# A change to a kernel

A Trainium2 kernel in Tile. Each change is traced through the code before it is run; then its result is given, and at the end why.

## The inputs

From the reference program:

~~~python
D_MODEL = 1024
BATCH = 1
SEQ = 512
DEPTH = 2
HEAD_DIM = 128
RET_HEADS = D_MODEL // (2 * HEAD_DIM)
RET_DK = HEAD_DIM
RET_DV = HEAD_DIM
HGRN_HEADS = D_MODEL // (2 * HEAD_DIM)
HGRN_DK = HEAD_DIM
HGRN_DV = HEAD_DIM
RET_WIDTH = RET_HEADS * RET_DV
HGRN_WIDTH = HGRN_HEADS * HGRN_DV
MIX_WIDTH = RET_WIDTH + HGRN_WIDTH
RET_QK_W = RET_HEADS * RET_DK
HGRN_QK_W = HGRN_HEADS * HGRN_DK
SPLIT_SIZES = (RET_QK_W, RET_QK_W, RET_WIDTH, RET_WIDTH,
               HGRN_QK_W, HGRN_QK_W, HGRN_WIDTH, HGRN_WIDTH)
IN_COLS = sum(SPLIT_SIZES)
D_FF = 2816
CONV_WIDTH = 3
CHUNK = 64
ROPE_BASE = 10000.0
EPS = 1e-6
N_MOD = 6
PLE_DIM = 256
HEAD_DIM_2 = 64
N_Q_HEADS = 16
N_KV_HEADS = 4
Q_PER_KV = N_Q_HEADS // N_KV_HEADS
WINDOW = 128
BLOCK = 128
ROPE_THETA = 10000.0
ATT_Q = N_Q_HEADS * HEAD_DIM_2
ATT_KV = N_KV_HEADS * HEAD_DIM_2
RW_HEADS = 16
RW_HEAD = 64
RW_DIM = RW_HEADS * RW_HEAD
DECAY_RANK = 64
ICLR_RANK = 64
GATE_RANK = 160
FFN_DIM = 2816
CONV_W = 3
def setup_inputs(seed=0):
    out = dict(first_inputs(seed))
    for name, value in second_inputs(seed + 1).items():
        if name != "x":
            out[name + "_2"] = value
    return out
def setup_inputs(seed=0):
    import zlib
    import numpy as np
    out = dict(_drawn_inputs(seed))
    spreads = {}
    factors = {'ret_norm_w': 6.259,
     'hgrn_norm_w': 5.295,
     'hgrn_lb_logits': 8.0,
     'norm2_w': 2.92,
     'conv_b': 8.0,
     'att_sinks_2': 4.739,
     'rw_gn_b_2': 4.947,
     'conv_b_2': 4.929}
    for name, (base, spread) in spreads.items():
        noise = np.random.default_rng([zlib.crc32(name.encode()), seed]).standard_normal(out[name].shape)
        drawn = base * np.exp(spread * noise) if base else spread * noise
        out[name] = __import__('jax').numpy.asarray(drawn.astype(out[name].dtype))
    for name, factor in factors.items():
        out[name] = (out[name] * factor).astype(out[name].dtype)
    return out
~~~

## The kernel

This version passes the check below. Parts that the changes do not touch are left out, as marked.

~~~python
# ... lines 1 to 4 stand in the diff
import concourse.tile as tile
from concourse import mybir
F32 = mybir.dt.float32
F32R = mybir.dt.float32r
I32 = mybir.dt.int32
U8 = mybir.dt.uint8
AF = mybir.ActivationFunctionType
ALU = mybir.AluOpType
AX = mybir.AxisListType
MUL, ADD, SUB, MAX = ALU.mult, ALU.add, ALU.subtract, ALU.max
P = 128
S = 512
D = 1024
KD = D // P
NF = 22
EPS = 1e-6
def _panels(w):
    k, m = w.shape
    return np.ascontiguousarray(w.reshape(k // P, P, m // P, P).transpose(2, 1, 0, 3))
def _fm(x):
    return np.ascontiguousarray(x.T.reshape(-1, P, x.shape[0]).transpose(1, 0, 2))
def _col(v):
    v = np.asarray(v).reshape(-1)
    if v.size % P:
        v = np.concatenate([v, np.zeros(P - v.size % P, v.dtype)])
    return v.reshape(-1, P).T
def _rows(w):
    k, m = w.shape
    return np.ascontiguousarray(w.reshape(k // P, P, m))
def _constants():
# ... lines 35 to 44 left out
    mm, tt = i[:, None], i[None, :]
    lv, masks = {}, []
    for h in (1, 2, 4, 8, 16, 32, 64):
        mid = (tt // (2 * h)) * 2 * h + h
        right = (tt // h) % 2 == 1
        lv[h] = np.where(right, (mm >= mid) & (mm <= tt), (mm > tt) & (mm < mid))
        sb, tb_ = mm // h, tt // h
        masks.append((sb % 2 == 0) & (tb_ == sb + 1))
    suf, pre = mm > tt, mm <= tt
    c["exps1"] = np.concatenate([lv[1], lv[2], lv[4], lv[8], lv[16], lv[32], lv[64], suf, lv[16], lv[32], lv[64], pre], axis=1).astype(np.float32)
    half = 32
# ... lines 56 to 79 left out
class Vec:
    def __init__(self):
        self.cols, self.idx, self.n = [], {}, 0
    def add(self, name, v):
        self.addc(name, _col(v))
    def addc(self, name, c):
        self.idx[name] = self.n
        self.cols.append(c)
        self.n += c.shape[1]
def pack(inp):
# ... lines 90 to 93 left out
    for l in range(2):
# ... lines 95 to 99 left out
        for n in ("w_out", "w_gate", "w_val", "w_down"):
            a[f"{n}{l}"] = _panels(f(n)[l])
        for n in ("ret_norm_w", "hgrn_norm_w", "norm1_w", "norm2_w", "ada_b", "conv_w", "conv_b", "hgrn_lb_logits"):
            v.add(f"{n}{l}", f(n)[l])
    v.add("final_norm_w", f("final_norm_w"))
    a["pos"] = np.ascontiguousarray(np.broadcast_to(f("positions_2"), (P, S)))
    for l in range(2):
        w = f("w_in_2")[l]
        a[f"q_win{l}"] = _panels(np.concatenate([w[:, :4864], w[:, 4896:]], axis=1))
        g = np.ascontiguousarray(w[:, 4864:4896].reshape(KD, P, 32).transpose(1, 0, 2))
# ... lines 110 to 112 left out
        lora = np.zeros((KD, P, 4, P), np.float32)
        cols = lambda m: m.reshape(m.shape[0], KD, P).transpose(1, 0, 2)
# ... lines 115 to 122 left out
        v.add(f"mu{l}", mu)
        for n in ("rw_a0", "rw_k_k", "rw_k_a", "rw_r_k", "norm_mix_pre", "norm_mix_post", "norm_ffn_pre", "norm_ffn_post", "norm_ple", "conv_w", "conv_b"):
            v.add(f"q_{n}{l}", f(n + "_2")[l])
# ... lines 126 to 129 left out
    a["vec"] = np.ascontiguousarray(np.concatenate(v.cols, axis=1))
    a.update(_constants())
    return a, v.idx
class Norm:
    def __init__(self, b):
        self.b, self.acc, self.begun = b, b.T("acc"), set()
    def add(self, x, cs):
        b, nc = self.b, self.b.nc
        n = cs.stop - cs.start
        if cs.start not in self.begun:
            nc.scalar.activation(self.acc[:, cs], x, AF.Square)
            self.begun.update(range(cs.start, cs.stop, S // 2))
        else:
            q = b.T("sq")[:, :n]
# ... lines 144 to 150 stand in the diff
            t = cs.start + j * P
            nc.tensor.matmul(p[:, j * w:j * w + w], self.acc[:, t:t + P], b.ones[:, :w], start=True, stop=True)
# ... lines 153 to 173 stand in the diff
        n = self.turn[kind, s] = self.turn.get((kind, s), -1) + 1
        return rings[n % len(rings)]
    def name(self, n):
        self.uid += 1
        return f"{n}{self.uid}"
# ... lines 179 to 192 stand in the diff
    def load_const(self, n, dt=F32):
        src = self.I[n]
        t = self.cp.tile(list(src.shape), dt, name="c_" + n)
        self.nc.sync.dma_start(t, src)
        return t
    def split(self, src, T=None):
        nc = self.nc
        sh = list(src.shape)
        T = T or self.T
        h, l = T("hi", F32R, sh), T("lo", F32R, sh)
        nc.scalar.activation(h, src, AF.Copy)
        nc.vector.tensor_tensor(out=l, in0=src, in1=h.bitcast(F32), op=SUB)
        return h, l
    def weights(self, ap):
# ... lines 207 to 213 stand in the diff
        return h, l
    def panel(self, ap):
        n = ap.shape[1]
        return [self.weights(ap[:, k:min(n, k + self.WK)]) for k in range(0, n, self.WK)]
    def mm_k(self, o, ws, acts, k, cs):
        nc = self.nc
        h, l = ws[k // self.WK]
        h, l = h[:, k % self.WK], l[:, k % self.WK]
        ah, al = [a[:, cs] for a in acts[k]]
        nc.tensor.matmul(o, h, ah, start=k == 0, stop=False)
        nc.tensor.matmul(o, h, al, start=False, stop=False)
        nc.tensor.matmul(o, l, ah, start=False, stop=k == len(acts) - 1)
    def mm3(self, o, panel, acts):
        ws = []
        for k in range(len(acts)):
            if k % self.WK == 0:
                ws.append(self.weights(panel[:, k:min(len(acts), k + self.WK)]))
            self.mm_k(o, ws, acts, k, slice(0, S))
    WK = 4
    HALVES = (slice(0, S // 2), slice(S // 2, S))
    def proj(self, panel, acts, bank=None):
        o = self.ps(bank)
        self.mm3(o, panel, acts)
        return o
    def tail(self, panels, acts, evac, after, n=3, m0=0):
# ... lines 239 to 245 stand in the diff
                    kept[m] = ws
# ... lines 247 to 271 stand in the diff
        o = [self.ps(t) for t in ("mm", "mm", "pa", "pa")]
        for k, (ah, al) in enumerate(acts):
            h, l = self.weights(panels[k])
            for tb in range(4):
                sl = slice(tb * P, tb * P + P)
                nc.tensor.matmul(o[tb], ah[:, sl], h, start=k == 0, stop=False)
                nc.tensor.matmul(o[tb], al[:, sl], h, start=False, stop=False)
                nc.tensor.matmul(o[tb], ah[:, sl], l, start=False, stop=k == KD - 1)
        return o
    def rsqrt(self, v):
        nc = self.nc
        sh = list(v.shape)
        i, y = self.small("ri", sh, I32), self.small("ry", sh)
        t = self.small("rt", sh)
        nc.vector.tensor_scalar(out=i, in0=v.bitcast(I32), scalar1=1, scalar2=None, op0=ALU.logical_shift_right)
        nc.vector.tensor_scalar(out=y.bitcast(I32), in0=i, scalar1=-1, scalar2=0x5F3759DF, op0=MUL, op1=ADD)
        for _ in range(3):
# ... lines 289 to 292 left out
    def norm(self):
        return Norm(self)
    def rms_bcast(self, xs):
        n = self.norm()
# ... lines 297 to 304 stand in the diff
        nc = self.nc
        h, l = H[k][0][:, cs], H[k][1][:, cs]
        if sh is None:
            nc.scalar.activation(h, t, AF.Copy)
            (nc.gpsimd if k % 2 else nc.vector).tensor_tensor(out=l, in0=t, in1=h.bitcast(F32), op=SUB)
        else:
            nc.scalar.activation(h, t, AF.Identity, bias=sh)
            nc.vector.scalar_tensor_tensor(out=l, in0=t, scalar=sh, in1=h.bitcast(F32), op0=ADD, op1=SUB)
    def put_norm(self, H, xs, w, b, cs, sh=None):
        n = cs.stop - cs.start
        for k, x in enumerate(xs):
            t = self.T("xn")[:, :n]
            self.nc.vector.scalar_tensor_tensor(out=t, in0=x[:, cs], scalar=w[:, k:k + 1], in1=b, op0=MUL, op1=MUL)
            self.put_split(H, t, cs, k, None if sh is None else sh[:, k:k + 1])
    def setup(self):
        nc = self.nc
        self.vt = self.cp.tile(list(self.I["vec"].shape), F32, name="vec")
        nc.sync.dma_start(self.vt, self.I["vec"])
        self._rest()
    def open_x(self):
        es = ExitStack()
        self.xp = es.enter_context(self.tc.tile_pool(name=self.name("x"), bufs=1))
        return es
    def load_x(self, src):
        nc = self.nc
        self.x = []
        for k in range(KD):
            t = self.xp.tile([P, S], F32, name=f"x{k}", tag=f"x{k}", bufs=1)
            nc.sync.dma_start(t, src[:, k] if src is self.I["x"] else src[k])
            self.x.append(t)
    def _rest(self):
        nc = self.nc
        self.ident = self.load_const("ident")
        self.ones = self.cp.tile([P, 32], F32, name="ones")
        nc.vector.memset(self.ones, 1.0)
    def ada(self, l, j):
        nc = self.nc
        raw = self.cp.tile([P, D], F32, name=self.name("ad"), tag="ad", bufs=2)
        nc.sync.dma_start(raw, self.I[f"ada{l}"][j])
        m = self.mods[l][j // 8][:, j % 8:j % 8 + 1]
        nc.vector.scalar_tensor_tensor(out=raw, in0=raw, scalar=1.0, in1=self.cact, op0=MUL, op1=MUL, accum_out=m)
        nc.vector.tensor_tensor(out=m, in0=m, in1=self.vec(f"ada_b{l}", j), op=ADD)
        if j // 8 in (1, 4):
            w = self.vec(f"norm{1 + j // 32}_w{l}", j % 8)
            nc.vector.scalar_tensor_tensor(out=m, in0=m, scalar=1.0, in1=w, op0=ADD, op1=MUL)
    def ada_next(self, n):
        for _ in range(min(n, len(self.todo))):
# ... lines 352 to 383 left out
        pt = self.ps("pb")
# ... lines 385 to 389 left out
    def U(self, n, dt=F32, shape=(P, S)):
        return self.cp.tile(list(shape), dt, name=self.name(n), tag="U", bufs=8)
    def retention(self, q, k, v, h):
        nc = self.nc
        p0, p1, p2 = self.ps("pb"), self.ps("pb"), self.ps("pb")
        where = [(p0, 0), (p1, 0), (p2, 0), (p1, 384)]
        sc = []
# ... lines 397 to 402 left out
        po = self.ps("pb")
# ... lines 404 to 417 left out
    def hgrn(self, gates, v, l, h):
# ... lines 419 to 422 left out
        pt = self.ps("pb")
# ... lines 424 to 435 left out
                p = self.ps("pb")
# ... lines 437 to 439 left out
        p = self.ps("pb")
# ... lines 441 to 456 left out
        for i in range(8):
# ... lines 458 to 466 left out
            p = self.ps("pb")
            for tb in range(4):
                sl = slice(tb * P, tb * P + P)
                nc.tensor.matmul(p[:, sl], a[:, sl], b[:, sl], start=True, stop=True)
            nc.vector.copy_predicated(pd3, self.lvmask[:, i:i + 1].to_broadcast([P, 4, P]), p.rearrange("p (b t) -> p b t", b=4))
        p = self.ps("pb")
# ... lines 473 to 477 left out
        p = self.ps("pb")
# ... lines 479 to 481 left out
        nc.scalar.activation(s2, p, AF.Copy)
        po = self.ps("pb")
        terms = [[(pd, 0, 0)], [(pd, 1, 1), (s1, 0, 0)], [(pd, 2, 2), (s2, 0, 0), (s2, 2, 1)], [(pd, 3, 3), (s1, 1, 2), (s2, 1, 0), (s2, 3, 1)]]
        for j, ts in enumerate(terms):
# ... lines 486 to 492 stand in the diff
        b = self.rms_bcast(self.x)
        bs = self.T("bs")
        nc.scalar.activation(bs, b, AF.Copy)
        H = self.new_H()
        win = self.I["win0"]
        banks = {16 + i: self.ps(t) for i, t in enumerate(("mm", "mm", "mm", "pa", "pa", "pb", "pb", "pb"))}
        for k in range(KD):
# ... lines 500 to 502 left out
            nc.vector.scalar_tensor_tensor(out=t, in0=self.x[k], scalar=mods[1][:, k:k + 1], in1=bs, op0=MUL, op1=MUL)
            self.put_split(H, t, slice(0, S), k, mods[0][:, k:k + 1])
            for i in range(0, 8, 4):
                ws = self.weights(win[16 + i:20 + i, :, k].rearrange("m p c -> p m c"))
                for j in range(4):
                    h, l = ws[0][:, j], ws[1][:, j]
                    o = banks[16 + i + j]
                    nc.tensor.matmul(o, h, H[k][0], start=k == 0, stop=False)
                    nc.tensor.matmul(o, h, H[k][1], start=False, stop=False)
                    nc.tensor.matmul(o, l, H[k][0], start=False, stop=k == KD - 1)
        return H, banks
    def mixer1(self, l, H, pre):
        nc = self.nc
        win = self.I[f"win{l}"]
        pj = lambda j: pre[j] if j in pre else self.proj(win[j], H)
        def vals(nm):
            out = []
            for p in self.proj_tok(self.I[f"{nm}{l}"], H):
                t = self.T("v")
                nc.scalar.activation(t, p, AF.Copy)
                out.append(t)
            return out
        gates = []
        for h in range(4):
            gates.append(self.hgrn_gates(pj(20 + h), pj(16 + h), l, h))
# ... lines 528 to 531 left out
        for h in range(4):
            po = self.hgrn(gates[h], hv, l, h)
            g = self.T("sg")
            nc.scalar.activation(g, pj(28 + h), AF.Silu)
            merged[4 + h] = self.head_out(po, self.vec(f"hgrn_norm_w{l}", h), g, self.U)
            rq.append(self.rotary(pj(h)))
            rk.append(self.rotary(pj(4 + h)))
            self.ada_next(3)
        rv = vals("rv")
        for h in range(4):
            po = self.retention(rq[h], rk[h], rv, h)
            g = self.T("sg")
            nc.scalar.activation(g, pj(12 + h), AF.Silu)
            merged[h] = self.head_out(po, self.vec(f"ret_norm_w{l}", h), g, self.T)
            self.ada_next(2)
        mods = self.mods[l]
        n, H2 = self.norm(), []
        def evac(m, o, cs):
# ... lines 550 to 574 stand in the diff
        t = self.T("cv")
        nc.scalar.activation(t, p, AF.Identity, bias=b, scale=w[2])
        nc.vector.scalar_tensor_tensor(out=t[:, 1:], in0=p[:, :S - 1], scalar=w[1], in1=t[:, 1:], op0=MUL, op1=ADD)
        nc.vector.scalar_tensor_tensor(out=t[:, 2:], in0=p[:, :S - 2], scalar=w[0], in1=t[:, 2:], op0=MUL, op1=ADD)
        return t
# ... lines 580 to 611 stand in the diff
                nc.vector.tensor_tensor(out=t, in0=o, in1=t, op=MUL)
                h, lo = self.U("hi", F32R), self.T("lo", F32R)
                nc.scalar.activation(h, t, AF.Copy)
                nc.vector.tensor_tensor(out=lo, in0=t, in1=h.bitcast(F32), op=SUB)
                G.append((h, lo))
                self.ada_next(3)
            wd = [self.I[f"w_down{l}"][m][:, f0:f1] for m in range(8)]
            def evac(m, o, cs):
                x = self.x[m][:, cs]
                nc.vector.scalar_tensor_tensor(out=x, in0=o, scalar=mods[5][:, m:m + 1], in1=x, op0=MUL, op1=ADD)
                if f1 == NF:
                    n.add(x, cs)
            if f1 < NF:
                for m in range(8):
                    evac(m, self.proj(wd[m], G), slice(0, S))
            else:
# ... lines 628 to 635 stand in the diff
        self.open_rings(es, self.RINGS1)
        es.enter_context(self.open_x())
        self.load_x(self.I["x"])
        self.gp = self.cp
        self.cp = es.enter_context(self.tc.tile_pool(name="c1", bufs=1))
        self.cact = self.cp.tile([P, D], F32, name="cact")
        nc.sync.dma_start(self.cact, self.I["c"])
        nc.scalar.activation(self.cact, self.cact, AF.Silu)
        self.mods = [[self.cp.tile([P, 8], F32, name=f"mod{l}{g}") for g in range(6)] for l in range(2)]
        self.todo = [(0, j) for j in range(16, 48)] + [(1, j) for j in range(48)]
        self.lower_bounds()
        H, pre = self.start1()
        self.rope1, self.decay1 = self.load_const("rope1"), self.load_const("decay1")
        ne = self.I["exps1"].shape[1]
        self.exps = self.cp.tile([P, ne], F32R, name="exps")
        for j in range(0, ne, 512):
            t = self.T("ex")
            nc.sync.dma_start(t, self.I["exps1"][:, j:j + 512])
            nc.vector.tensor_copy(self.exps[:, j:j + 512], t)
        self.lvmask = self.cp.tile([P, 8, P], U8, name="lvmask")
        for j in range(0, 8, 4):
            t = self.T("lm")
            nc.sync.dma_start(t, self.I["lvmask"][:, j:j + 4].rearrange("p a t -> p (a t)"))
            nc.vector.tensor_copy(self.lvmask[:, j:j + 4], t.rearrange("p (a t) -> p a t", a=4))
        for l in range(2):
            H, pre = self.mixer1(l, H, pre)
            H, pre = self.ffn1(l, H, pre)
# ... lines 663 to 669 stand in the diff
            self.nc.scalar.dma_start(xs[k], self.x[k])
        return xs
    def dram(self, n, shape, bufs=2):
        return self.dp.tile(list(shape), F32, name=self.name(n), tag=n, bufs=bufs)
    def rope_tables(self):
# ... lines 675 to 686 left out
        rest, src = 2.0 * np.pi, a
        for i in range(4):
            bits = 8 if i < 3 else 24
            e = np.floor(np.log2(abs(rest)))
            q = 2.0 ** (e - bits + 1)
            part = float(np.round(rest / q) * q)
            rest -= part
            nc.vector.scalar_tensor_tensor(out=r, in0=kf, scalar=-part, in1=src, op0=MUL, op1=ADD)
# ... lines 695 to 714 left out
    def att_kv(self, l, H, pre):
        nc = self.nc
        win = self.I[f"q_win{l}"]
# ... lines 718 to 729 left out
            pt = self.ps("pb")
# ... lines 731 to 733 left out
    def att_scores(self, l, g, n, qs):
        nc = self.nc
        sink = self.vec(f"q_sink{l}", 4 * g, 4)
        mx, sm, nm, es = [self.small("am", (P, 4), bufs=16) for _ in range(4)]
        sc = []
# ... lines 739 to 741 left out
            p = self.ps("sc")
            t = self.at.tile([P, S], F32, name=self.name("sc"), tag="sc", bufs=5)
# ... lines 744 to 768 left out
            pt = self.ps("pb")
# ... lines 770 to 775 left out
        po = self.ps("pb")
# ... lines 777 to 782 left out
    def attention(self, l, H, od, pre):
        nc = self.nc
        win = self.I[f"q_win{l}"]
# ... lines 786 to 789 left out
        qs, os_, scs = {0: q(0)}, {}, {}
# ... lines 791 to 818 left out
    def rw_low(self, l, H, pre):
        nc = self.nc
        win = self.I[f"q_win{l}"]
# ... lines 822 to 836 left out
    def rw_a(self, l, i, H, st):
        nc = self.nc
        win = self.I[f"q_win{l}"]
# ... lines 840 to 844 left out
        pa = self.ps("pa")
        nc.tensor.matmul(pa, lo[0:64, 1], self.ad[0:64], start=True, stop=True)
        ic = self.T("ic")
        nc.scalar.activation(ic, pa, AF.Tanh, bias=self.ha0[l][:, i:i + 1], scale=0.5)
        pl = self.ps("pa")
# ... lines 850 to 855 left out
        pc = self.ps("pa")
# ... lines 857 to 868 left out
        pn = self.ps("pa")
        for tb in range(4):
            nc.tensor.matmul(pn[:, tb * 64:tb * 64 + 64], sq[:, tb * P:tb * P + P], self.hsel, start=True, stop=True)
        n2 = self.small("n2", (P, 8))
# ... lines 873 to 888 left out
        x2 = self.ra.tile([P, 8, 2, 64], F32, name=self.name("x2"), tag="x2", bufs=2)
# ... lines 890 to 892 left out
            p = self.ps("pa")
# ... lines 894 to 931 left out
        for n, shape in (("wx", (P, 8, 65)), ("bk", (P, 8, 2, 64)), ("x2", (P, 8, 2, 64))):
# ... lines 933 to 935 left out
    def rw_prep(self, l, i, H, st):
        nc = self.nc
        win = self.I[f"q_win{l}"]
# ... lines 939 to 944 left out
        wx, bk, x2 = st["wx"], st["bk"], st["x2"]
# ... lines 946 to 960 left out
        add = [self.rb.tile([P, 8, P], F32, name=self.name("add"), tag="add", bufs=4) for _ in range(2)]
        sv = [self.T("sv") for _ in range(2)]
        for c0 in range(0, 8, 4):
            p = self.ps("pb")
            for c in range(c0, c0 + 4):
                nc.tensor.matmul(p[:, (c - c0) * P:(c - c0) * P + P], bk[:, c], rd[:, c], start=True, stop=True)
            pv = p.rearrange("p (c f) -> p c f", c=4)
            for h in range(2):
                hs = slice(64 * h, 64 * h + 64)
                os_ = slice(64 * (1 - h), 64 * (1 - h) + 64)
# ... lines 971 to 973 left out
        pb = self.ps("pb")
        nc.tensor.matmul(pb, self.blk1, pr, start=True, stop=True)
# ... lines 976 to 978 left out
        for src, kind in ((bh, 0), (kh, 1), (v, 2)):
            pt = self.ps("pb")
            for tb_ in range(4):
                nc.tensor.transpose(pt[:, tb_ * P:tb_ * P + P], src[:, tb_ * P:tb_ * P + P], self.ident)
            for h in range(2):
                dc = slice(64 * h, 64 * h + 64)
                for c2 in range(2):
                    sp = pt.rearrange("p (b f) -> p b f", b=4)[64 * c2:64 * c2 + 64, :, dc]
# ... lines 987 to 996 left out
        for c0 in range(0, 8, 4):
            p = self.ps("pb")
            for c in range(c0, c0 + 4):
                nc.tensor.matmul(p[:, (c - c0) * P:(c - c0) * P + P], tb[:, c], x2[:, c], start=True, stop=True)
            pv = p.rearrange("p (c f) -> p c f", c=4)
# ... lines 1002 to 1013 left out
                p = self.ps("pb")
# ... lines 1015 to 1017 left out
        st.update(add=add, sv=sv, bo=bo, ready=self.now + 3.5 + 1.0)
        yield 3.5, 0.0
    def rw_seq(self, l, i, st):
        nc = self.nc
        add, sv, bo = st["add"], st["sv"], st["bo"]
        c3 = lambda a: a.rearrange("p (c t) -> p c t", c=8)
        y = self.T("y")
        for c in range(8):
            p = self.ps("pa")
            for h in range(2):
                hs, os_ = slice(64 * h, 64 * h + 64), slice(64 * (1 - h), 64 * (1 - h) + 64)
# ... lines 1029 to 1033 left out
                nc.scalar.activation(c3(y)[os_, c], o[os_], AF.Copy)
            yield 0.45, 0.7
        st["seq"] = True
        mn, vr = self.small("mn", (P, 8)), self.small("vr", (P, 8))
        nc.vector.tensor_reduce(out=mn, in_=c3(y), axis=AX.X, op=ADD)
# ... lines 1039 to 1043 left out
        nc.vector.tensor_reduce(out=vr, in_=c3(q), axis=AX.X, op=ADD)
# ... lines 1045 to 1047 left out
        yield 0.0, 6.0
        yf = self.T("yf")
        for c0 in range(0, 8, 4):
            p = self.ps("pa")
            for c in range(c0, c0 + 4):
                nc.tensor.transpose(p[0:64, (c - c0) * P:(c - c0) * P + P], c3(y)[:, c], self.ident)
            pv = p.rearrange("p (c f) -> p c f", c=4)
            for h in range(2):
                hs, os_ = slice(64 * h, 64 * h + 64), slice(64 * (1 - h), 64 * (1 - h) + 64)
                gw, gb = [self.vec(f"q_{n}{l}", 2 * i + h)[0:64] for n in ("rw_gn_w", "rw_gn_b")]
                nc.scalar.activation(c3(yf)[hs, c0:c0 + 4], pv[0:64, :, os_], AF.Identity, bias=gb, scale=gw)
        lo = self.rb.tile([P, 2, P], F32, name=self.name("lorb"), tag="lorb", bufs=1)
        nc.sync.dma_start(lo, self.I[f"q_lora{l}"][i][:, 2:4])
        pg = self.ps("pa")
        nc.tensor.matmul(pg, lo[:, 0], self.sg1, start=True, stop=False)
        nc.tensor.matmul(pg, lo[64:96, 1], self.ad[64:96], start=False, stop=True)
        nc.gpsimd.tensor_tensor(out=yf, in0=yf, in1=bo, op=ADD)
        nc.vector.tensor_tensor(out=yf, in0=pg, in1=yf, op=MUL)
        nc.scalar.dma_start(self.yd[i], yf)
        yield 2.6, 0.0
    def block2_consts(self, es):
        nc = self.nc
        self.cp = es.enter_context(self.tc.tile_pool(name="c2", bufs=1))
        self.rw = es.enter_context(self.tc.tile_pool(name="rw", bufs=1))
# ... lines 1072 to 1074 left out
        for l in range(2):
            for lst, n, w, a, b in ((self.omu, "mu", 27, -1.0, 1.0), (self.oka, "q_rw_k_a", 8, -0.5, 1.0), (self.hka, "q_rw_k_a", 8, 0.5, 0.0), (self.ha0, "q_rw_a0", 8, 0.5, 0.0)):
                t = self.cp.tile([P, w], F32, name=self.name("om"))
                nc.vector.tensor_scalar(out=t, in0=self.vec(f"{n}{l}", 0, w), scalar1=a, scalar2=b, op0=MUL, op1=ADD)
                lst.append(t)
# ... lines 1080 to 1086 stand in the diff
            (nc.gpsimd if m % 2 else nc.vector).tensor_tensor(out=x, in0=x, in1=y, op=ADD)
            then(m, x, cs)
    def interleave(self, gens, fill=()):
        live = [[self.now, g, s] for s, g in gens]
        rest = [[self.now, g, s] for s, g in fill]
        while live:
            t = next((t for t in live + rest if t[0] <= self.now + 1e-9), None)
            if t is None:
                self.now = min(t[0] for t in live + rest)
                continue
            self.S = t[2]
            try:
                pe, lat = next(t[1])
                self.now += pe
                t[0] = self.now + lat
            except StopIteration:
                (live if t in live else rest).remove(t)
    def reload(self, src):
        out = []
        for i in range(8):
            t = self.T("yl")
            self.nc.sync.dma_start(t, src[i])
            out.append(self.split(t, self.TH))
        return out
    def mixer2(self, l, H, pre):
        nc = self.nc
        win = self.I[f"q_win{l}"]
        self.lo_eng = nc.gpsimd
        self.now = 0.0
        self.yd = self.dram("yd", (KD, P, S))
        od, md = self.dram("od", (KD, P, S)), self.dram("md", (KD, P, S))
        sga, sgb = self.dram("ga", (KD, P, S)), self.dram("gb", (KD, P, S))
        def gate(dst, j0, i):
            t = self.T("gt")
            nc.scalar.activation(t, self.proj(win[j0 + i], H), AF.Tanh, scale=0.5)
            nc.scalar.dma_start(dst[i], t)
        def gates():
            for i in range(8):
                gate(sga, 38, i)
                yield 5.2, 0.0
                gate(sgb, 46, i)
                yield 5.2, 0.0
        st = [dict() for _ in range(8)]
# ... lines 1130 to 1136 left out
        self.S = "K"
        self.rw_low(l, H, pre)
        with ExitStack() as es:
            self.at = es.enter_context(self.tc.tile_pool(name="at", bufs=1))
            self.ra = es.enter_context(self.tc.tile_pool(name="ra", bufs=1))
# ... lines 1142 to 1148 left out
        with ExitStack() as es:
            self.rb = es.enter_context(self.tc.tile_pool(name="rb", bufs=1))
# ... lines 1151 to 1154 left out
            def preps():
                for i in range(8):
                    while solved[i // 2] > self.now or i >= 2 and "seq" not in st[i - 2]:
                        yield 0.0, 0.5
                    yield from self.rw_prep(l, i, H, st[i])
            def seqs():
                for i in range(8):
                    while "ready" not in st[i] or st[i]["ready"] > self.now:
                        yield 0.0, 0.5
                    yield from self.rw_seq(l, i, st[i])
            def att_out():
                Y = self.reload(od)
                for m in range(8):
                    g = self.T("g")
                    nc.sync.dma_start(g, sga[m])
                    o = self.proj(self.I[f"q_w_o_att{l}"][m], Y)
                    nc.vector.scalar_tensor_tensor(out=g, in0=g, scalar=1.0, in1=o, op0=ADD, op1=MUL)
                    nc.scalar.dma_start(md[m], g)
            self.interleave([("A", seqs()), ("K", preps())])
            self.S = "G"
            for _ in gates():
                pass
            self.S = "M"
            att_out()
        return sgb, md
    def mixer2_out(self, l, sgb, md):
        nc = self.nc
        Y = self.reload(self.yd)
        M = []
        for m in range(8):
            g, t = self.T("g"), self.T("g")
            nc.sync.dma_start(g, sgb[m])
            nc.sync.dma_start(t, md[m])
            o = self.proj(self.I[f"q_w_o_rw{l}"][m], Y)
            nc.vector.scalar_tensor_tensor(out=g, in0=g, scalar=1.0, in1=o, op0=ADD, op1=MUL)
            nc.gpsimd.tensor_tensor(out=g, in0=g, in1=t, op=ADD)
            M.append(self.split(g, self.TG))
        self.lo_eng = nc.vector
        return M
    def TG(self, n, dt=F32, shape=(P, S), tag="gs", bufs=16):
        return self.fp.tile(list(shape), dt, name=self.name(n), tag=tag, bufs=bufs)
    def TY(self):
        return self.TG("ys", tag="ys", bufs=8)
    def mix_out(self, l, M):
        nc = self.nc
        ys, n1, n2, H = [None] * 8, self.norm(), self.norm(), []
        wu = self.I[f"q_w_up{l}"]
        def evac(m, o, cs):
            if ys[m] is None:
# ... lines 1204 to 1210 stand in the diff
    def ffn2(self, l, H, pre):
# ... lines 1212 to 1230 stand in the diff
                uv = []
                for ff in (f, NF + f):
                    cw = [self.vec(f"q_conv_w{l}", j * 2 * NF + ff) for j in range(3)]
                    uv.append(self.conv(pj(ff), cw, self.vec(f"q_conv_b{l}", ff)))
                nc.scalar.activation(uv[0], uv[0], AF.Gelu_apprx_tanh)
                nc.vector.tensor_tensor(out=uv[0], in0=uv[0], in1=uv[1], op=MUL)
                G.append(self.split(uv[0], self.TG))
            wd = [self.I[f"q_w_down{l}"][m][:, f0:f1] for m in range(8)]
            def evac(m, o, cs):
                if f0 == 0:
                    ys[m] = self.TY()
                    nc.scalar.activation(ys[m], o, AF.Copy)
                else:
                    y = ys[m][:, cs]
                    nc.vector.tensor_tensor(out=y, in0=o, in1=y, op=ADD)
                    if f1 == NF:
                        n.add(y, cs)
            if f1 < NF:
                for m in range(8):
                    evac(m, self.proj(wd[m], G), slice(0, S))
# ... lines 1251 to 1272 stand in the diff
                ys[m] = self.TY()
                nc.sync.dma_start(ys[m], ed[m])
            g = self.T("g")[:, :cs.stop - cs.start]
            nc.scalar.activation(g, o, AF.Sigmoid)
            y = ys[m][:, cs]
            nc.vector.tensor_tensor(out=y, in0=y, in1=g, op=MUL)
            n1.add(y, cs)
        n2 = self.norm() if l == 0 else None
        def then(m, x, cs):
            nc.scalar.dma_start(dst[m][:, cs], x)
            if l == 0:
                n2.add(x, cs)
        post = lambda i: self.post_half(ys, n1, self.vec(f"q_norm_ple{l}", 0, 8), i, then)
# ... lines 1286 to 1346 stand in the diff
    nc = bacc.Bacc("TRN2", target_bir_lowering=False, num_devices=1)
    I = {n: nc.dram_tensor(f"in_{n}", a.shape, mybir.dt.from_np(a.dtype), kind="ExternalInput").ap() for n, a in arrays.items()}
    out = nc.dram_tensor("out", (P, KD, S), F32, kind="ExternalOutput").ap()
    with tile.TileContext(nc) as tc:
        build(tc, I, out, idx)
# ... lines 1352 to 1354 left out
~~~

## The check

Each version is built for the chip and then run in the instruction-level simulator with its race detector on. The run must end, and the outputs must be finite and agree with the reference within bounds. A version can fail by a data race, a semaphore race, a deadlock, NaN or inf, wrong values, a read of memory that it has not written, or a refusal by the build. The simulator fills memory that was never written with NaN and refuses most reads of bytes that still belong to an earlier tile. Tile gives a tile its slot at its first write; tiles of one tag take their slots in the order in which the code first writes them, while other ready work may be reordered; a deadlock over slots is found when the kernel is built.

## Change 1, to the kernel above

~~~diff
--- before.py
+++ after.py
@@ -1,4 +1,5 @@
 from contextlib import ExitStack
+from itertools import chain
 import numpy as np
 import concourse.bacc as bacc
 import concourse.bass as bass
@@ -144,7 +145,12 @@
             nc.scalar.activation(q, x, AF.Square)
             nc.vector.tensor_tensor(out=self.acc[:, cs], in0=self.acc[:, cs], in1=q, op=ADD)
     def rstd(self, cs):
+        for _ in self.steps(cs):
+            pass
+        return self.bank
+    def steps(self, cs, wait=0.0):
         b, nc = self.b, self.b.nc
+        yield wait
         w, nt = 32, (cs.stop - cs.start) // P
         p = b.ps("pb")
         for j in range(nt):
@@ -153,21 +159,31 @@
         v = b.small("var", (P, nt))
         nc.vector.tensor_scalar(out=v, in0=p[:, 0:nt * w:w], scalar1=1.0 / D, scalar2=EPS, op0=MUL, op1=ADD)
         r = b.rsqrt(v)
+        yield 2.6
         o = b.ps("pb")
         for j in range(nt):
             nc.tensor.matmul(o[:, j * P:j * P + P], r[:, j:j + 1].to_broadcast([P, P]), b.ident, start=True, stop=True)
-        return o[:, :nt * P]
+        self.bank = o[:, :nt * P]
+def weave(work, chain=()):
+    for wait in chain:
+        while wait > 0.0:
+            t = next(work, None)
+            if t is None:
+                break
+            wait -= t
+    for _ in work:
+        pass
 class Builder:
     def __init__(self, tc, es, I, idx):
         self.tc, self.nc, self.I, self.idx = tc, tc.nc, I, idx
         pool = lambda n, b, **k: es.enter_context(tc.tile_pool(name=n, bufs=b, **k))
-        self.cp, self.sp = pool("c", 1), pool("s", 2)
+        self.cp, self.sp, self.hp, self.wp = pool("c", 1), pool("s", 2), pool("h", 1), pool("w", 1)
+        self.pp = pool("ps", 1, space=bass.MemoryType.PSUM)
         self.dp = pool("d", 1, space=bass.MemoryType.DRAM)
         self.uid = 0
         self.lo_eng = self.nc.vector
     def open_rings(self, es, cfg):
-        pool = lambda n, **k: es.enter_context(self.tc.tile_pool(name=self.name(n), bufs=1, **k))
-        self.rp, self.wp, self.pp = pool("r"), pool("w"), pool("ps", space=bass.MemoryType.PSUM)
+        self.rp = es.enter_context(self.tc.tile_pool(name=self.name("r"), bufs=1))
         self.cfg, self.S, self.turn = cfg, "M", {}
     def ring(self, kind, s):
         rings = self.cfg[kind][s]
@@ -179,14 +195,18 @@
     def T(self, n="t", dt=F32, shape=(P, S), s=None):
         r = self.ring("tiles", s or self.S)
         return self.rp.tile(list(shape), dt, name=self.name(n), tag=r, bufs=self.cfg["size"][r])
+    def TH(self, n, dt=F32, shape=(P, S)):
+        return self.hp.tile(list(shape), dt, name=self.name(n), tag="H", bufs=2 * KD)
     def B(self, n="b", dt=F32, shape=(P, 4, S)):
         return self.cp.tile(list(shape), dt, name=self.name(n), tag="B", bufs=4)
     def small(self, n, shape, dt=F32, bufs=3):
         return self.sp.tile(list(shape), dt, name=self.name(n), tag="%s%d" % (n, int(np.prod(shape[1:]))), bufs=bufs)
     def ps(self, tag=None, shape=(P, S)):
-        if tag is None:
-            tag = self.ring("banks", self.S)
-        return self.pp.tile(list(shape), F32, name=self.name("ps"), tag=tag, bufs=self.cfg["size"][tag])
+        tag = tag or self.S
+        if tag in self.cfg["banks"]:
+            tag = self.ring("banks", tag)
+        return self.pp.tile(list(shape), F32, name=self.name("ps"), tag=tag, bufs=self.BANKS[tag])
+    BANKS = {"x1": 1, "x2": 1, "sc": 1, "mg": 1, "pa": 2, "pb": 2}
     def vec(self, n, j=0, w=1):
         i = self.idx[n] + j
         return self.vt[:, i:i + w]
@@ -207,7 +227,7 @@
         nc = self.nc
         sh = list(ap.shape)
         r = self.ring("weights", self.S)
-        raw, h, l = [self.wp.tile(sh, dt, name=self.name(n), tag=n + r, bufs=self.cfg["size"].get(n + r, self.cfg["size"][r])) for n, dt in (("raw", F32), ("wh", F32R), ("wl", F32R))]
+        raw, h, l = [self.wp.tile(sh, dt, name=self.name(n), tag=n + r, bufs=2) for n, dt in (("raw", F32), ("wh", F32R), ("wl", F32R))]
         nc.sync.dma_start(raw, ap)
         nc.scalar.activation(h, raw, AF.Copy)
         self.lo_eng.tensor_tensor(out=l, in0=raw, in1=h.bitcast(F32), op=SUB)
@@ -239,7 +259,7 @@
         for m in range(m0, 8 - n):
             evac(m, self.proj(panels[m], acts), slice(0, S))
         kept = {}
-        for i, cs in enumerate(self.HALVES):
+        def part(cs):
             for m in range(8 - n, 8):
                 ws = kept[m] if m in kept else self.panel(panels[m])
                 if n <= 3:
@@ -247,25 +267,38 @@
                 o = self.ps()[:, :S // 2]
                 for k in range(len(acts)):
                     self.mm_k(o, ws, acts, k, cs)
+                    if k % 4 == 3:
+                        yield 1.3
                 evac(m, o, cs)
-            after(i)
-    def head(self, panels, acts, banks=None):
-        ws = []
+                yield 0.33 * (len(acts) % 4)
+        weave(part(self.HALVES[0]))
+        weave(part(self.HALVES[1]), after(0))
+        for _ in after(1):
+            pass
+    def head(self, panels, acts):
+        kept, rest = panels[:3], panels[3:]
+        ws = [[] for _ in kept]
         os_ = []
+        def others(cs):
+            for j, p in enumerate(rest, len(kept)):
+                w = self.panel(p)
+                for k in range(len(acts)):
+                    self.mm_k(os_[j][:, cs], w, acts, k, cs)
+                    if k % 2:
+                        yield 0.65
         def step(i):
             cs = self.HALVES[i]
             if i == 0:
-                ws.extend([] for _ in panels)
-                os_.extend(self.ps(t) for t in (banks or [None] * len(panels)))
-                for k in range(len(acts)):
-                    for j, p in enumerate(panels):
-                        if k % self.WK == 0:
-                            ws[j].append(self.weights(p[:, k:k + self.WK]))
-                        self.mm_k(os_[j][:, cs], ws[j], acts, k, cs)
-            else:
-                for k in range(len(acts)):
-                    for j in range(len(panels)):
-                        self.mm_k(os_[j][:, cs], ws[j], acts, k, cs)
+                os_.extend(self.ps() for _ in panels)
+                yield from others(cs)
+            for k in range(len(acts)):
+                for j, p in enumerate(kept):
+                    if i == 0 and k % self.WK == 0:
+                        ws[j].append(self.weights(p[:, k:k + self.WK]))
+                    self.mm_k(os_[j][:, cs], ws[j], acts, k, cs)
+                yield 0.33 * len(kept)
+            if i:
+                yield from others(cs)
         return step, os_
     def proj_tok(self, panels, acts):
         nc = self.nc
@@ -297,8 +330,6 @@
         for x in xs:
             n.add(x, slice(0, S))
         return n.rstd(slice(0, S))
-    def TH(self, *a):
-        return self.T(*a, s="H")
     def new_H(self):
         return [(self.TH("hi", F32R), self.TH("lo", F32R)) for _ in range(KD)]
     def put_split(self, H, t, cs, k, sh=None):
@@ -486,7 +517,8 @@
             for n, (src, blk, i) in enumerate(ts):
                 nc.tensor.matmul(po[:, j * P:j * P + P], src[:, blk * P:blk * P + P], v[i][:, h * P:h * P + P], start=n == 0, stop=n == len(ts) - 1)
         return po
-    HEAD1 = (20, 16, 21)
+    HEAD1 = (20, 16, 21, 17, 22)
+    FFN1 = (("gate", 0), ("val", 0), ("gate", 1), ("val", 1), ("gate", 2))
     def start1(self):
         nc = self.nc
         mods = self.mods[0]
@@ -550,25 +582,25 @@
             x = self.x[m][:, cs]
             nc.vector.scalar_tensor_tensor(out=x, in0=o, scalar=mods[2][:, m:m + 1], in1=x, op0=MUL, op1=ADD)
             n.add(x, cs)
-        nxt = self.follow(n, H2, [self.I[f"w_gate{l}"][0], self.I[f"w_val{l}"][0], self.I[f"w_gate{l}"][1]], mods[4], mods[3])
+        nxt = self.follow(n, H2, [self.I[f"w_{n_}{l}"][f] for n_, f in self.FFN1], mods[4], mods[3])
         self.tail(self.I[f"w_out{l}"], merged, evac, nxt)
         return H2, nxt.banks
-    def follow(self, n, H, panels, w, sh=None, banks=None, pre=None):
+    def follow(self, n, H, panels, w, sh=None, pre=None, more=()):
         def half(i):
             if pre:
-                pre(i)
+                yield from pre(i)
             cs = self.HALVES[i]
             if i == 0:
                 H.extend(self.new_H())
-            self.put_norm(H, self.x, w, n.rstd(cs), cs, sh)
+            yield from n.steps(cs, 9.0 if pre else 4.0)
+            self.put_norm(H, self.x, w, n.bank, cs, sh)
         def after(i):
             if i == 0:
-                half(0)
+                yield from half(0)
             else:
-                step, after.banks = self.head(panels, H, banks)
-                step(0)
-                half(1)
-                step(1)
+                step, after.banks = self.head(panels, H)
+                weave(chain(step(0), more), half(1))
+                weave(step(1))
         return after
     def conv(self, p, w, b):
         nc = self.nc
@@ -580,32 +612,29 @@
     def ffn1(self, l, H, pre):
         nc = self.nc
         mods = self.mods[l]
-        pre = list(pre)
-        pj = lambda w, f: pre.pop(0) if pre else self.proj(self.I[f"{w}{l}"][f], H)
+        pre = dict(zip(self.FFN1, pre))
+        pj = lambda w, f: pre[w, f] if (w, f) in pre else self.proj(self.I[f"w_{w}{l}"][f], H)
         n, H2 = self.norm(), []
         if l == 0:
             win = self.I["win1"]
             nxt = self.follow(n, H2, [win[j] for j in self.HEAD1], self.mods[1][1], self.mods[1][0])
         else:
-            xs = self.dram("xs", (KD, P, S))
-            def nxt(i):
+            xs, n2, win = self.dram("xs", (KD, P, S)), self.norm(), self.I["q_win0"]
+            def fin(i):
                 cs = self.HALVES[i]
-                b = n.rstd(cs)
+                yield from n.steps(cs, 4.0)
+                b = n.bank
                 for k in range(KD):
                     x = self.x[k][:, cs]
                     nc.vector.scalar_tensor_tensor(out=x, in0=x, scalar=self.vec("final_norm_w", k), in1=b, op0=MUL, op1=MUL)
                     nc.scalar.dma_start(xs[k][:, cs], x)
-            nxt.banks = xs
-        gate = {}
+                    n2.add(x, cs)
+            nxt = self.follow(n2, H2, [win[j] for j in self.HEAD2], self.vec("q_norm_mix_pre0", 0, 8), pre=fin, more=self.ple_embed(0, self.U))
+            self.xs = xs
         for f0, f1 in ((0, 8), (8, 15), (15, 22)):
             G = []
             for f in range(f0, f1):
-                pg = gate.pop(f, None)
-                if pg is None:
-                    pg = pj("w_gate", f)
-                o = pj("w_val", f)
-                if f == 0:
-                    gate[1] = pj("w_gate", 1)
+                pg, o = pj("gate", f), pj("val", f)
                 cw = [self.vec(f"conv_w{l}", j * NF + f) for j in range(3)]
                 t = self.conv(pg, cw, self.vec(f"conv_b{l}", f))
                 nc.scalar.activation(t, t, AF.Silu)
@@ -628,8 +657,9 @@
                 self.tail(wd, G, evac, nxt)
         return H2, nxt.banks
     RINGS1 = {
-        "tiles": {"M": ["T"], "H": ["T"]}, "weights": {"M": ["w"]}, "banks": {"M": ["mm", "mm", "mm", "pa", "pa"]},
-        "size": {"T": 34, "w": 6, "raww": 3, "mm": 3, "pa": 2, "pb": 3},
+        "tiles": {"M": ["T"]}, "weights": {"M": ["wk", "wa", "wg"]},
+        "banks": {"mm": ["x1", "x2", "sc"], "M": ["x1", "x2", "sc", "pa", "pa"], "pb": ["pb", "mg", "pb"]},
+        "size": {"T": 18},
     }
     def block1(self, es):
         nc = self.nc
@@ -663,7 +693,7 @@
             if l == 0:
                 pre = dict(zip(self.HEAD1, pre))
         self.cp = self.gp
-        return pre
+        return H, pre
     def spill_x(self):
         xs = self.dram("xs", (KD, P, S))
         for k in range(KD):
@@ -1080,7 +1110,8 @@
     def post_half(self, ys, n, w, i, then):
         nc = self.nc
         cs = self.HALVES[i]
-        b = n.rstd(cs)
+        yield from n.steps(cs, 4.0)
+        b = n.bank
         for m in range(KD):
             y, x = ys[m][:, cs], self.x[m][:, cs]
             nc.vector.scalar_tensor_tensor(out=y, in0=y, scalar=w[:, m:m + 1], in1=b, op0=MUL, op1=MUL)
@@ -1204,7 +1235,7 @@
                 ys[m] = self.TY()
             nc.scalar.activation(ys[m][:, cs], o, AF.Copy, scale=0.5)
             n1.add(ys[m][:, cs], cs)
-        nxt = self.follow(n2, H, [wu[0], wu[NF], wu[1]], self.vec(f"q_norm_ffn_pre{l}", 0, 8),
+        nxt = self.follow(n2, H, [wu[j] for j in self.FFN2], self.vec(f"q_norm_ffn_pre{l}", 0, 8),
                           pre=lambda i: self.post_half(ys, n1, self.vec(f"q_norm_mix_post{l}", 0, 8), i, lambda m, x, cs: n2.add(x, cs)))
         self.tail(self.I[f"q_w_out{l}"], M, evac, nxt, n=8)
         return H, nxt.banks
@@ -1212,19 +1243,19 @@
         nc = self.nc
         ys, n = [None] * 8, self.norm()
         wu = self.I[f"q_w_up{l}"]
-        pre = {0: pre[0], NF: pre[1], 1: pre[2]}
+        pre = dict(zip(self.FFN2, pre))
         pj = lambda ff: pre.pop(ff) if ff in pre else self.proj(wu[ff], H)
         wg = self.I[f"q_w_ple_gate{l}"]
         X = []
         def nxt(i):
+            chain = self.post_half(ys, n, self.vec(f"q_norm_ffn_post{l}", 0, 8), i, lambda m, x, cs: self.put_split(X, x, cs, m))
             if i == 0:
                 X.extend((self.T("xh", F32R, s="X"), self.TG("xl", F32R, tag="xl", bufs=8)) for _ in range(KD))
+                yield from chain
             else:
                 step, nxt.banks = self.head([wg[m] for m in range(3)], X)
-                step(0)
-            self.post_half(ys, n, self.vec(f"q_norm_ffn_post{l}", 0, 8), i, lambda m, x, cs: self.put_split(X, x, cs, m))
-            if i:
-                step(1)
+                weave(step(0), chain)
+                weave(step(1))
         for f0, f1 in ((0, 8), (8, 15), (15, 22)):
             G = []
             for f in range(f0, f1):
@@ -1251,22 +1282,22 @@
             else:
                 self.tail(wd, G, evac, nxt)
         return X, nxt.banks
-    def ple_embed(self, l):
+    def ple_embed(self, l, T):
         nc = self.nc
         pv = []
         for j in range(2):
             t = self.T("p")
             nc.sync.dma_start(t, self.I[f"q_p{l}"][:, j])
-            pv.append(self.split(t, self.TH))
-        ed = self.dram("ed", (KD, P, S))
+            pv.append(self.split(t, T))
+        self.ed = self.dram("ed", (KD, P, S))
         for m in range(8):
             e = self.T("e")
             nc.scalar.activation(e, self.proj(self.I[f"q_w_ple{l}"][m], pv), AF.Copy)
-            nc.scalar.dma_start(ed[m], e)
-        return ed
-    def ple(self, l, ed, X, pre, out):
-        nc = self.nc
-        ys, n1, H = [None] * 8, self.norm(), []
+            nc.scalar.dma_start(self.ed[m], e)
+            yield 1.3
+    def ple(self, l, X, pre, out):
+        nc = self.nc
+        ys, n1, H, ed = [None] * 8, self.norm(), [], self.ed
         dst = self.dram("xs", (KD, P, S)) if l == 0 else out.rearrange("p k t -> k p t")
         def evac(m, o, cs):
             if ys[m] is None:
@@ -1286,61 +1317,45 @@
         nxt = post
         if l == 0:
             win = self.I["q_win1"]
-            nxt = self.follow(n2, H, [win[j] for j in self.HEAD2], self.vec("q_norm_mix_pre1", 0, 8), pre=post)
+            nxt = self.follow(n2, H, [win[j] for j in self.HEAD2], self.vec("q_norm_mix_pre1", 0, 8), pre=post, more=self.ple_embed(1, self.TG))
         for m in range(3):
             evac(m, pre[m], slice(0, S))
         self.tail(self.I[f"q_w_ple_gate{l}"], X, evac, nxt, n=5, m0=3)
         return dst, H, nxt.banks if l == 0 else None
     HEAD2 = (36, 37, 9)
+    FFN2 = (0, NF, 1, NF + 1, 2, NF + 2)
     RINGS2 = {
-        "tiles": {"H": ["H"], "K": ["K"], "A": ["A"], "G": ["G"], "M": ["A"], "X": ["K"]},
+        "tiles": {"K": ["K"], "A": ["A"], "G": ["G"], "M": ["A"], "X": ["K"]},
         "weights": {"K": ["wk"], "A": ["wa"], "G": ["wg"], "M": ["wk", "wa", "wg"]},
         "banks": {"K": ["x1"], "A": ["x2"], "G": ["mg"], "M": ["x1", "x2", "sc", "mg", "pa", "pa"]},
-        "size": {"H": 16, "K": 10, "A": 11, "G": 2, "wk": 2, "wa": 2, "wg": 2, "x1": 1, "x2": 1, "sc": 1, "mg": 1, "pa": 2, "pb": 2},
+        "size": {"K": 10, "A": 11, "G": 2},
     }
-    def block2(self, es0, xs, out):
+    def block2(self, es0, H, pre, out):
         nc = self.nc
         self.open_rings(es0, self.RINGS2)
-        eds = [self.ple_embed(l) for l in range(2)]
-        ex = self.open_x()
-        self.load_x(xs)
-        n, H = self.norm(), []
-        for k in range(KD):
-            n.add(self.x[k], slice(0, S))
-        w = self.vec("q_norm_mix_pre0", 0, 8)
-        win = self.I["q_win0"]
-        nxt = self.follow(n, H, [win[j] for j in self.HEAD2], w)
-        nxt(0)
-        nxt(1)
-        pre = nxt.banks
+        xs = self.xs
         for l in range(2):
-            self.x = None
-            ex.close()
             with ExitStack() as es:
                 self.block2_consts(es)
                 mid = self.mixer2(l, H, pre)
-            ex = self.open_x()
-            self.load_x(xs)
-            with ExitStack() as es:
-                self.fp = es.enter_context(self.tc.tile_pool(name=self.name("fp"), bufs=1))
-                M = self.mixer2_out(l, *mid)
-                H, pre = self.mix_out(l, M)
-                X, pre = self.ffn2(l, H, pre)
-                xs, H, pre = self.ple(l, eds[l], X, pre, out)
-        ex.close()
-def build(tc, I, out, idx, which=(1, 2)):
+            with self.open_x():
+                self.load_x(xs)
+                with ExitStack() as es:
+                    self.fp = es.enter_context(self.tc.tile_pool(name=self.name("fp"), bufs=1))
+                    M = self.mixer2_out(l, *mid)
+                    H, pre = self.mix_out(l, M)
+                    X, pre = self.ffn2(l, H, pre)
+                    xs, H, pre = self.ple(l, X, pre, out)
+                self.x = None
+def build(tc, I, out, idx):
     with ExitStack() as es:
         b = Builder(tc, es, I, idx)
         b.setup()
-        xs = I["x"]
-        if 1 in which:
-            with ExitStack() as e1:
-                xs = b.block1(e1)
-        if 2 in which:
-            with ExitStack() as e2:
-                b.block2(e2, xs, out)
-        else:
-            tc.nc.sync.dma_start(out.rearrange("p k t -> k p t"), xs)
+        with ExitStack() as e1:
+            H, pre = b.block1(e1)
+        b.x = None
+        with ExitStack() as e2:
+            b.block2(e2, H, pre, out)
 def kernel(**inputs):
     from concourse.bass_utils import run_bass_kernel_spmd
     arrays, idx = pack(inputs)
~~~

### Trace

1. The diff, hunk by hunk.
   - Import: `chain` from itertools.
   - `Norm.rstd` is now driven by the generator `steps`, which yields `wait`, then 2.6, and leaves its result in `self.bank`. It uses two "pb" PSUM tiles. `weave` is new.
   - Builder: pools `hp`, `wp`, `pp` become global. `TH` uses tag "H" with 16 bufs. `ps` resolves its tag through the rings, and `BANKS` is 1+1+1+1+2+2.
   - `weights`: every raw/wh/wl tag has bufs=2.
   - `tail` and `head` become generators. `head` keeps three panels and reloads the rest.
   - HEAD1 and FFN1 go to five panels; FFN2 to six.
   - `follow` takes `more`. `ffn1` at l=1 goes straight into block 2's norm, with `more=self.ple_embed(0, self.U)`.
   - RINGS1 has 18 "T" tiles and weights wk, wa, wg. RINGS2 loses H and the bank sizes.
   - `post_half`, `ffn2`, `ple`, `ple_embed`, `block2` and `build` follow suit.

2. Do the PSUM tags fit? The eight banks are x1, x2, sc, mg, two pa and two pb. The Trainium skill's PSUM page gives 8 banks of 2 KiB per partition, and each `[P, S]` F32 tile is 2 KiB. In `start1`, three "mm" requests ring through x1, x2, sc; two "pa" are direct; three consecutive "pb" requests cover pb, mg, pb from any starting turn. `rms_bcast` drew two "pb" tiles earlier, but its result is copied to `bs` before the eight are asked for. Eight tiles in eight banks: closed by the `BANKS` line.

3. Do the five-panel heads match their consumers? `dict(zip(self.FFN1, pre))` keys (gate,0), (val,0), (gate,1), (val,1), (gate,2), and `pj` looks them up by (w, f). HEAD1 keys 20, 16, 21, 17, 22 and is zipped in `block1` when l == 0. The M ring has exactly five entries, so the sixth request returns to the first head's bank, whose reader comes earlier in the code. Closed for these two heads.

4. `head` with five panels: in `step(0)`, `others` streams two panels, four `weights` calls, each used up at once. The kept three then make 3 x 2 = 6 calls. The ring has three tags of two slots, so the kept six hold every wh and wl slot until `step(1)`. In `step(1)` the kept matmuls come before `others` asks for slots again, so those slots free in order. With five panels nothing asks for weights between the kept loads and `step(1)`. Closed, but the full holding matters for any caller that adds work in between.

5. `tail`: `weave(part(HALVES[1]), after(0))` advances part two for 4.0, emits the sum matmuls, advances 2.6, then the broadcast and `put_norm`. Is `acc` half 0 complete? `part(HALVES[0])` is fully drained first, and half 1 of `acc` is a different slice, as `begun` is filled in steps of S//2. Does new H overwrite one still in use? Old H's last `proj` is traced before the tail, so its 16 slots release. Closed.

6. `ffn1` at l=1. `nxt` is `follow(n2, ..., HEAD2, pre=fin, more=self.ple_embed(0, self.U))`. HEAD2 has three panels, so `rest` is empty. `after(1)` runs `weave(chain(step(0), more), half(1))`, then `weave(step(1))`. The question is what `more` needs while `step(1)` is still to come.

7. Run by hand. `half(1)` first yields 4.0 from `fin`. `step(0)` yields 0.99 per k, so five yields (4.95) pass. The 2.6 takes three more (2.97), giving k = 5, 6, 7: all eight k, six `weights` calls, two per tag of wk, wa, wg. `fin` then scales x and calls `n2.add`.

8. Next `n2.steps(cs, 9.0)` yields 9.0. `step(0)` is exhausted, so `chain` moves to `ple_embed`: two `T("p")`, four U splits, then per m a `proj`, `e = self.T("e")`, and a yield of 1.3. Seven yields make 9.1, so e0 to e6 are traced here. The 2.6 brings e7 and then the end of the work. Only after that does `half(1)` reach `put_norm`, which writes `T("xn")`.

9. Are the U tiles a problem? The last `G` holds seven "hi" tiles in eight slots and `ple_embed` takes four, but both parts of the tail are drained before `after(1)`, so G's readers precede. Closed.

10. Weight slots for `ple_embed`. Its first `proj` calls `self.weights` once, for its ring tag's wh and wl. Both slots of that tag belong to kept HEAD2 weights, whose last readers are the `step(1)` matmuls `self.mm_k(os_[j][:, cs], ws[j], acts, k, cs)` with cs = HALVES[1]. Could those simply be scheduled first? Ready work may be reordered, so they could if their inputs were ready. They read H's second half.

11. Who writes H's second half? `put_split` in `half(1)`, from `t = self.T("xn")`. In RINGS1, `T` always gives tag "T" (`"tiles": {"M": ["T"]}`). The tiles e0 to e7 carry the same tag and are written earlier in the code. First writes of one tag keep code order, so the first xn cannot get its slot before e0 is written, free slots among the 18 notwithstanding.

12. The cycle: e0's activation waits for the first `ple_embed` matmuls; those wait for wh/wl slots; the slots wait for HEAD2's `step(1)` matmuls; those wait for H half 1; that waits for xn; xn waits behind e0 on tag "T". Every link is printed, and no schedule breaks it.

13. Banks give a second knot. HEAD2 holds three of the five M-ring places. The eight `ple_embed` projections go round all five, so some come to x1, x2 or sc, each with one buffer. A held one there is released only after `step(1)` and mixer2's reads. With reordering this alone depends on mixer2's left-out lines and on the next pools' space, so it is not needed for the finding.

14. Remaining places. `ple` at l=0 uses `more=self.ple_embed(1, self.TG)`, also with six kept weights in two-slot tags and `T("e")` in the ring that `xn` uses ("A" for M). The same cycle shape recurs there, later. `ffn2`'s `head` has three panels and no `more`, so it escapes. `mix_out` has six panels and no `more`: fine.

15. Space. Block 2's rings were 39 T/H tiles plus 18 weights and are now 23 + 16 + 18, unchanged. Block 1 loses 16 T tiles, gains 16 H tiles, and weights go from 15 to 18 tiles of 2 KiB, a growth of 6 KiB. The full total cannot be formed from what is printed, so a refusal for space stays a small possibility.

16. Weighing. The cycle of step 12 is met on every schedule at the end of block 1, while the kernel is built. The bank knot comes behind it, and space is unproven. The forecast is a deadlock over slots.

Verdict before the run: it deadlocks (chance of passing: 4 in 100).

### Result

The version deadlocked.

~~~text
DeadlockException: Deadlock detected!
Tile wh2652_12759 (needed by I-12762, InstActivation from kernel.py::232) is waiting for a slot of tag 'whwk' of pool 'w' (bufs=2); all of that tag's slots are held by wh2612_12576, wh2621_12630.
Tile raw2681_12854 (needed by I-12857, InstDMACopy from kernel.py::231) is waiting for a slot of tag 'rawwk' of pool 'w' (bufs=2); all of that tag's slots are held by raw2651_12758, raw2666_12806.
Tile wh2657_12775 (needed by I-12778, InstActivation from kernel.py::232) is waiting for a slot of tag 'whwa' of pool 'w' (bufs=2); all of that tag's slots are held by wh2615_12585, wh2624_12639.
Tile wh2662_12791 (needed by I-12794, InstActivation from kernel.py::232) is waiting for a slot of tag 'whwg' of pool 'w' (bufs=2); all of that tag's slots are held by wh2618_12594, wh2627_12648.
Tile raw2691_12889 (needed by I-12892, InstDMACopy from kernel.py::231) is waiting for a slot of tag 'rawwa' of pool 'w' (bufs=2); all of that tag's slots are held by raw2656_12774, raw2671_12822.
Tile raw3788_18416 (needed by I-18419, InstDMACopy from kernel.py::231) is waiting for a slot of tag 'rawwg' of pool 'w' (bufs=2); all of that tag's slots are held by raw2661_12790, raw2676_12838.
If the tiles on a line above must be live at the same time, raise bufs= for their tag or give some of them another tag.
  line 1365, in kernel: with tile.TileContext(nc) as tc:
~~~

## Trying a fix

Steps 10 to 12 found this. `wh2652`, `wh2657` and `wh2662` are `ple_embed`'s first weights; the six tiles holding `whwk`, `whwa` and `whwg` are the kept HEAD2 weights, read last in `step(1)`. The embedding has to take its slots before they are loaded, in both callers.

~~~diff
--- before.py
+++ after.py
@@ -600,5 +600,5 @@
             else:
                 step, after.banks = self.head(panels, H)
-                weave(chain(step(0), more), half(1))
+                weave(chain(more, step(0)), half(1))
                 weave(step(1))
         return after
~~~

The embedding's weights and banks now wait only for tail readers traced earlier, and every e precedes the head's loads. Nothing then asks for weights between the six kept loads and `step(1)`. Both callers still overlap the embedding with the norm chain. The three HEAD2 banks are also drawn after the eight projections. Risks are mixer2's left-out reads, with one head bank possibly holding a `pa` slot, and the unproven space total; passing is the likelier end. Chance of passing: 77 in 100.

The patched version passed the check.

The pass shows that tracing `ple_embed` before the kept loads is enough, and the same line serves `ple`; it does not show that this is the only cure, so "has to" above is too strict. The version was not run on a chip. The patch cures the fault and keeps the weave, but gives up having the head's first-half matmuls come first under the norm chain. The forecast's "now wait only for tail readers traced earlier" is too narrow: with six weight slots and five banks (six in `ple`), later projections also wait for earlier ones of the eight.

## Why change 1 failed

The rule that decides is stated with the check: tiles of one tag are first written in code order. So xn, on which `step(1)` depends, cannot pass an e that was traced before it, however many slots are free. That link through "T" is read from the code; the message names only weight slots.

Before the change `block2` ran both `ple_embed` calls to their end before any of its own heads was loaded, so no kept weights stood between a projection and its slot.

On a chip. The build stops while the instructions are being ordered, so no program exists and nothing reaches a chip.

The trace in hindsight. Step 1 is loose in one point: `tail` and `head` are not generators themselves, only their inner `part`, `others` and `step` are. Nothing rested on that. Steps 10 to 12 decided it. Step 8's weave count fits the message too: from raw2681 to raw2691 is ten names, the usual five from one projection to the next (raw, wh, wl, then the next e and its bank) and five for the `ps`, `var` and three `rsqrt` tiles traced before the eighth.

The bank knot of step 13 is not reported and was not run by itself. Step 13 makes it depend on left-out mixer2 lines, but it needs none of them: a held HEAD2 bank is still written by the `step(1)` matmuls, and these wait for xn, which waits behind e0 to e7 on tag "T". In the patched version the projections take their banks before HEAD2's, so it is absent. The repeat in `ple` (step 14) goes through the same repaired line. Step 15's space doubt is settled by the pass, as the patch leaves the pools and their sizes alone.

To carry over. When independent work is woven between loading kept tiles and their last use, count the slots it needs of the tags they fill, and check whether its tiles come first in a tag that the last use depends on.
